# Two hybrid mixing layers with four gated channel groups and residual

A Trainium2 kernel in raw Bass, and a series of changes to it. Each change is traced through the code, then its result is given.

Each engine runs its own instruction stream with a loop over `DEPTH` = 2 layers, and every order between engines is a semaphore wait. The sync engine streams the weights as granules into four `raw` buffers. The scalar engine rounds each granule into `hi[r]`, the vector engine writes the remainder into `lo[r]`, and the tensor engine multiplies both parts into PSUM, using `loaded`, `rounded`, `split` and `multiplied` as the handshake. Between granules the engines work on the four groups D, C, B and A with transposes, scores, decays and gates, and the pool engine computes the inverse roots and rope tables. Semaphore counts run on across the layers, so `Signal.at(l, n)` adds `l * per_layer` to a count within a layer.

## The inputs

The reference program's inputs, by name, type and shape:

~~~text
x: float32 [1, 256, 2048]
norm_g: float32 [2, 2048]
w_in: float32 [2, 2048, 5984]
ret_norm_g: float32 [2, 512]
gla_wa2_f: float32 [2, 16, 256]
gla_ba_f: float32 [2, 256]
gla_wa2_b: float32 [2, 16, 256]
gla_ba_b: float32 [2, 256]
gla_norm_g: float32 [2, 512]
pool_w: float32 [2, 4, 128, 128]
pool_scale: float32 [2, 512]
mla_q_norm_g: float32 [2, 512]
mla_wq_b: float32 [2, 512, 768]
mla_kv_norm_g: float32 [2, 256]
mla_wkv_b: float32 [2, 256, 1024]
mla_qk_norm_q: float32 [2, 192]
mla_qk_norm_k: float32 [2, 192]
w_out: float32 [2, 2048, 2048]
~~~

## The kernel

This version passes the check below. Parts that the changes do not touch are left out, as marked.

~~~python
from contextlib import ExitStack
import concourse.bass as bass
from concourse import mybir
F32 = mybir.dt.float32
F32R = mybir.dt.float32r
I32 = mybir.dt.int32
ALU = mybir.AluOpType
ACT = mybir.ActivationFunctionType
AX_X = mybir.AxisListType.X
P = 128
D_MODEL, SEQ, DEPTH = 2048, 256, 2
MT = SEQ // P
KT = D_MODEL // P
GROUP_W = D_MODEL // 4
HEADS = 4
HD = GROUP_W // HEADS
GT = GROUP_W // P
EPS = 1e-6
GLA_DK, GLA_RANK, GLA_TAU, GLA_CHUNK = 64, 16, 16.0, 64
POOL_WINDOWS = (2, 4, 8, 16)
POOL_REACH = P + max(POOL_WINDOWS) // 2
NOPE, ROPE, Q_RANK, KV_RANK = 128, 64, 512, 256
QK_W = NOPE + ROPE
LAT_W = KV_RANK + 2 * GLA_RANK + ROPE
WA_ROW = 32
RING = 4
GRAN = 2 * 512
SLOT = {"D": 0, "C": GT, "B": 2 * GT, "A": 3 * GT}
STAGES = (
# ... lines 30 to 35 left out
PLAN = []
END = {}
# ... lines 38 to 41 left out
GRANULES = len(PLAN)
PER_RING = GRANULES // RING
assert GRANULES % RING == 0 and len(STAGES) % 2 == 0
STAGE_OF = {n_: s_ for s_, (n_, *_) in enumerate(STAGES)}
CONSTS, nc_ = {}, 0
for n_, w_ in (("ident", P), ("tri_f", P), ("tri_b", P), ("after", P), ("before", P),
               ("decay", HEADS * 3 * P), ("rcos", MT * HD // 2), ("rsin", MT * HD // 2),
               ("mcos", MT * ROPE // 2), ("msin", MT * ROPE // 2), ("mnsin", MT * ROPE // 2),
               ("band", 4 * MT * POOL_REACH)):
    CONSTS[n_] = (nc_, w_)
    nc_ += w_
CONST_W = nc_
G_NORM, G_Y, G_QN, G_KVN, G_QK = 0, KT, 2 * KT, 2 * KT + 4, 2 * KT + 6
GAIN_W = 2 * KT + 8
M_POOL, M_WA, M_ROPE = 0, GROUP_W, 2 * GROUP_W
MAT_W = 2 * GROUP_W + 2 * ROPE
class Signal:
    def __init__(self, sem, per_layer):
        self.sem, self.per_layer = sem, per_layer
    def at(self, l, n):
        return l * self.per_layer + n
def build(nc, x_in, stream, mats_in, gains_in, consts_in, out):
    with ExitStack() as ctx:
        def sb(name, shape, dt=F32):
            return ctx.enter_context(nc.sbuf_tensor(name, shape, dt))
        def signal(name, per_layer):
            return Signal(ctx.enter_context(nc.semaphore(name)), per_layer)
        raw = [sb(f"raw{r}", [P, GRAN]) for r in range(RING)]
        hi = [sb(f"hi{r}", [P, GRAN], F32R) for r in range(RING)]
        lo = [sb(f"lo{r}", [P, GRAN], F32R) for r in range(RING)]
        xT_hi = sb("xT_hi", [P, KT, SEQ], F32R)
        xT_lo = sb("xT_lo", [P, KT, SEQ], F32R)
        yT_hi = sb("yT_hi", [P, KT, SEQ], F32R)
        yT_lo = sb("yT_lo", [P, KT, SEQ], F32R)
        x = sb("x", [P, MT, D_MODEL])
        consts = sb("consts", [P, CONST_W])
        gains_all = sb("gains_all", [P, DEPTH * GAIN_W])
        gains = sb("gains", [P, GAIN_W])
        mats = sb("mats", [P, MAT_W])
# ... lines 81 to 88 left out
        stat = sb("stat", [P, 64])
        def const(name):
            at, w = CONSTS[name]
            return consts[:, at:at + w]
        def area(at, width, pattern=None, **sizes):
            v = work[:, at:at + width]
            return v.rearrange(pattern, **sizes) if pattern else v
# ... lines 96 to 130 left out
        def stats(n):
            at = [next(cols) for _ in range(n)][0]
            return stat[:, at:at + n]
        def stats_d(n):
            at = [next(cols_d) for _ in range(n)][0]
            return work[:, at:at + n]
        x_sq = stats(MT * 4).rearrange("p (m c) -> p m c", m=MT)
        x_ms, x_rs = stats(MT), stats(MT)
        lq_sq, lq_ms, lq_rs = stats(MT), stats(MT), stats(MT)
        lk_sq, lk_ms, lk_rs, kpe_sq = stats(MT), stats(MT), stats(MT), stats(MT)
        q_sq, q_rs, k_sq, k_rs = stats_d(8), stats_d(8), stats_d(8), stats_d(8)
        q_ms, k_ms = q_sq, k_sq
        top, neg_top, p_sum, p_inv = stats_d(8), stats_d(8), stats_d(8), stats_d(8)
        o_sq, o_ms, o_rs = stats(8), stats(8), stats(8)
        minus_half = stats(8)
        pair = [[ctx.enter_context(nc.psum_tensor(f"pair{a}{m}", [P, 512], F32)) for m in range(MT)]
                for a in range(2)]
        bank = [ctx.enter_context(nc.psum_tensor(f"bank{b}", [P, 512], F32)) for b in range(4)]
        loaded = [signal(f"loaded{r}", 16 * PER_RING) for r in range(RING)]
        rounded = [signal(f"rounded{r}", PER_RING) for r in range(RING)]
        split = [signal(f"split{r}", PER_RING) for r in range(RING)]
        multiplied = [signal(f"multiplied{r}", PER_RING) for r in range(RING)]
        taken = [signal(f"taken{a}", len(STAGES)) for a in range(2)]
        x_loaded = [signal(f"x_loaded{c}", 0) for c in range(4)]
        ident_loaded = signal("ident_loaded", 0)
        gains_loaded = signal("gains_loaded", 0)
        consts_loaded = signal("consts_loaded", 0)
        mats_loaded = signal("mats_loaded", 16)
        stored = signal("stored", 0)
        cleared = signal("cleared", 0)
        bits_ready = signal("bits_ready", 2)
        added = [signal(f"added{c}", MT) for c in range(4)]
        gains_ready = signal("gains_ready", 1)
        act_step = signal("act_step", 4)
        dve_step = signal("dve_step", 24)
        pool_step = signal("pool_step", 0)
        tabs_ready = signal("tabs_ready", 6)
        x_filled, xT_rounded, xT_ready = signal("x_filled", 8), signal("xT_rounded", KT), signal("xT_ready", KT)
        x_squared, x_ms_ready, x_rs_ready = signal("x_squared", 8), signal("x_ms_ready", 1), signal("x_rs_ready", 1)
        zq_ready, zlat_ready = signal("zq_ready", MT), signal("zlat_ready", MT)
        lq_squared, lq_ms_ready, lq_rs_ready = signal("lq_squared", MT), signal("lq_ms_ready", 1), signal("lq_rs_ready", 1)
        lk_squared, lk_ms_ready, lk_rs_ready = signal("lk_squared", 2 * MT), signal("lk_ms_ready", 1), signal("lk_rs_ready", 1)
        lq_filled, lqT_rounded, lqT_ready = signal("lq_filled", 2), signal("lqT_rounded", 4), signal("lqT_ready", 4)
        lk_filled, lkT_rounded, lkT_ready = signal("lk_filled", 1), signal("lkT_rounded", 2), signal("lkT_ready", 2)
# ... lines 175 to 180 left out
        ob_sq_read, oa_sq_read = signal("ob_sq_read", 2), signal("oa_sq_read", 2)
        q_scaled, k_scaled = signal("q_scaled", 1), signal("k_scaled", 1)
        q_turned, k_turned = signal("q_turned", 1), signal("k_turned", 1)
        tq_filled, qT_rounded, qT_ready = signal("tq_filled", 2), signal("qT_rounded", 2), signal("qT_ready", 2)
        tk_filled, kT_rounded, kT_ready = signal("tk_filled", 2), signal("kT_rounded", 2), signal("kT_ready", 2)
        tr_filled, qr_ready, krT_ready = signal("tr_filled", 2), signal("qr_ready", 2), signal("krT_ready", 1)
        sd_filled, top_ready, probs_ready = signal("sd_filled", 4), signal("top_ready", 4), signal("probs_ready", 8)
        inv_ready = signal("inv_ready", 1)
        pt_filled, probsT_ready, pv_done = signal("pt_filled", 4), signal("probsT_ready", 4), signal("pv_done", 4)
        yD_ready, yD_filled = signal("yD_ready", 8), signal("yD_filled", 2)
        yTD_rounded, yTD_ready = signal("yTD_rounded", 4), signal("yTD_ready", 4)
        u_ready, cp_filled, pooled_ready = signal("u_ready", MT), signal("cp_filled", 2), signal("pooled_ready", 2)
        cm_filled, yC_ready, yC_filled = signal("cm_filled", 2), signal("yC_ready", 2), signal("yC_filled", 2)
        yTC_rounded, yTC_ready = signal("yTC_rounded", 4), signal("yTC_ready", 4)
        zb_ready, v_b_ready = signal("zb_ready", MT), signal("v_b_ready", MT)
        la_filled, soft_ready, la_ready = signal("la_filled", 2), signal("soft_ready", 2), signal("la_ready", 2)
        cum_filled, e_ready = signal("cum_filled", 2), signal("e_ready", 4)
        rem_filled, e_rem_ready = signal("rem_filled", 2), signal("e_rem_ready", 2)
        tb_filled, q_b_ready, k_b_ready = signal("tb_filled", 2), signal("q_b_ready", 4), signal("k_b_ready", 2)
        k_dec_ready = signal("k_dec_ready", 4)
        sb_filled, picked_ready, score_b_ready = signal("sb_filled", 4), signal("picked_ready", 4), signal("score_b_ready", 2)
        kv_filled, kv_kept, state_ready = signal("kv_filled", 6), signal("kv_kept", 12), signal("state_ready", 8)
        ob_filled, ob_squared, ob_ms_ready, ob_rs_ready = (
            signal("ob_filled", 2), signal("ob_squared", 2), signal("ob_ms_ready", 1), signal("ob_rs_ready", 1))
        yB_ready, yB_filled = signal("yB_ready", 8), signal("yB_filled", 2)
        yTB_rounded, yTB_ready = signal("yTB_rounded", 4), signal("yTB_ready", 4)
        z_rq_ready, z_rk_ready, v_a_ready = signal("z_rq_ready", MT), signal("z_rk_ready", MT), signal("v_a_ready", MT)
        rq_turned, rk_turned = signal("rq_turned", 2), signal("rk_turned", 2)
        aq_filled, qT_a_ready = signal("aq_filled", 2), signal("qT_a_ready", 2)
        ak_filled, kT_a_ready = signal("ak_filled", 2), signal("kT_a_ready", 2)
        sa_filled, score_a_ready = signal("sa_filled", 4), signal("score_a_ready", 4)
        oa_filled, oa_squared, oa_ms_ready, oa_rs_ready = (
            signal("oa_filled", 2), signal("oa_squared", 2), signal("oa_ms_ready", 1), signal("oa_rs_ready", 1))
        yA_ready, yA_filled = signal("yA_ready", 8), signal("yA_filled", 2)
        yTA_rounded, yTA_ready = signal("yTA_rounded", 4), signal("yTA_ready", 4)
        def bcast(ap, axis, n):
            shape = list(ap.shape)
            assert shape[axis] == 1
            shape[axis] = n
            return ap.broadcast_to(shape)
        def per_head(s):
            return s.rearrange("p (m h o) -> p m h o", m=MT, o=1)
        block = ctx.enter_context(nc.Block())
        @block.sync
        def _(sp):
            with sp.Fori(0, DEPTH) as l:
                sp.wait_ge(cm_filled.sem, cm_filled.at(l, 0))
                sp.wait_ge(la_ready.sem, la_ready.at(l, 0))
                sp.dma_start(mats[:], mats_in[l]).then_inc(mats_loaded.sem, 16)
                with sp.Fori(0, PER_RING) as k:
                    for r in range(RING):
                        sp.wait_ge(split[r].sem, l * PER_RING + k)
                        sp.dma_start(raw[r][:], stream[l, k, r]).then_inc(loaded[r].sem, 16)
            for c in range(4):
                sp.wait_ge(added[c].sem, DEPTH * MT)
                sp.dma_start(out.rearrange("(m p) (c n) -> c p m n", p=P, c=4)[c],
                             x[:, :, c * 512:(c + 1) * 512]).then_inc(stored.sem, 16)
            sp.wait_ge(stored.sem, 64)
        @block.tensor
        def _(pe):
            pe.wait_ge(ident_loaded.sem, 16)
            ident = const("ident")
            with pe.Fori(0, DEPTH) as l:
                pos = [0]
                def wait(sig, n):
                    pe.wait_ge(sig.sem, sig.at(l, n))
                def granules(upto):
                    for j in range(pos[0], upto):
                        s, slots = PLAN[j]
                        name, width, src, base, n_slots, per = STAGES[s]
                        a, r = s % 2, j % RING
                        first = slots[0] == base
                        if first:
                            wait(taken[a], MT * (s // 2))
                        if name == "mq":
                            wait(xT_ready, slots[-1] + 1)
# ... lines 257 to 260 left out
                        if name == "out0" and slots[0] % GT == 0:
                            wait((yTD_ready, yTC_ready, yTB_ready, yTA_ready)[slots[0] // GT], 4)
                        wait(split[r], j // RING + 1)
                        t_hi, t_lo = (xT_hi, xT_lo) if src == "x" else (yT_hi, yT_lo)
                        for i, slot in enumerate(slots):
                            w_hi = hi[r][:, i * 512:i * 512 + width]
                            w_lo = lo[r][:, i * 512:i * 512 + width]
                            for m in range(MT):
# ... lines 269 to 274 left out
                                mm = nc.tensor.matmul(acc, a_lo, w_hi, start=False, stop=last)
                        mm.then_inc(multiplied[r].sem, 1)
                    pos[0] = upto
                def turn(b, tiles):
                    for i, tile in enumerate(tiles):
                        t = nc.tensor.transpose(bank[b][:, i * P:(i + 1) * P], tile, ident)
                    return t
                def turn_x(f):
                    turn(f % 4, [x[:, m, kt * P:(kt + 1) * P] for kt in (2 * f, 2 * f + 1)
                                 for m in range(MT)]).then_inc(x_filled.sem, 1)
                for f in range(8):
                    if f == 0:
                        wait(yA_ready, 0)
                    if f == 2:
                        wait(yTA_ready, 0)
                    if f >= 4:
                        wait(xT_ready, 2 * (f - 4) + 2)
                    if f % 2 == 0:
                        pe.wait_ge(x_loaded[f // 2].sem, 16)
                        wait(added[f // 2], 0)
                    turn_x(f)
                    if f == 5:
# ... lines 297 to 361 left out
                def turn_probs(h):
                    b = 2 + h % 2
                    if h < 2:
                        wait(probs_ready, 8)
                    else:
                        wait(probsT_ready, h - 1)
                    turn(b, [probs[:, m, h, j * P:(j + 1) * P] for j in range(MT)
                             for m in range(MT)]).then_inc(pt_filled.sem, 1)
                def times_v(h):
                    wait(probsT_ready, h + 1)
                    for m in range(MT):
                        for j in range(MT):
                            mm = nc.tensor.matmul(bank[m][:, h * HD:(h + 1) * HD],
                                                  probsT[:, h % 2, j, m * P:(m + 1) * P],
                                                  kv_sb[:, j, h, NOPE:NOPE + HD],
                                                  start=(h == 0 and j == 0), stop=(h == 3 and j == 1),
                                                  skip_group_check=True)
                    mm.then_inc(pv_done.sem, 1)
# ... lines 380 to 390 left out
                def turn_y(b0, y, filled):
                    for f in range(2):
                        turn(b0 + f, [y[:, m, kt * P:(kt + 1) * P] for kt in (2 * f, 2 * f + 1)
                                      for m in range(MT)]).then_inc(filled.sem, 1)
# ... lines 395 to 397 left out
                wait(u_ready, MT)
                pe.wait_ge(consts_loaded.sem, 16)
                band = const("band").rearrange("p (g s t) -> p g s t", g=4, s=MT)
                for f in range(2):
# ... lines 402 to 413 left out
                for m in range(MT):
                    for g in range(4):
                        mm = nc.tensor.matmul(bank[2 + m][:, g * P:(g + 1) * P],
                                              pooledT[:, g, m * P:(m + 1) * P],
                                              mats[:, M_POOL + g * P:M_POOL + (g + 1) * P],
                                              start=True, stop=True)
                    mm.then_inc(cm_filled.sem, 1)
                granules(63)
                wait(yC_ready, 2)
                turn_y(0, gate1, yC_filled)
                wait(aT_ready, 1)
                for m in range(MT):
                    nc.tensor.matmul(bank[2 + m][:], aT[:, m, :], mats[:, M_WA:M_WA + GROUP_W],
                                     start=True, stop=True).then_inc(la_filled.sem, 1)
                granules(68)
                wait(la_ready, 2)
                wait(yTC_ready, 4)
                for d, tri in enumerate(("tri_f", "tri_b")):
# ... lines 432 to 449 left out
                def scores_b(m):
                    for d in range(2):
                        if m == 0:
                            wait(e_rem_ready, d + 1)
                        for f in range(2):
                            mm = nc.tensor.matmul(
                                bank[(2 + 2 * m + d) % 4][:, f * SEQ:(f + 1) * SEQ],
                                e_neg[:, d, f, m * P:(m + 1) * P],
                                q_heads[:, d, f, :, m * P:(m + 1) * P], start=True, stop=True)
                        mm.then_inc(sb_filled.sem, 1)
                wait(q_b_ready, 4)
                wait(k_b_ready, 2)
# ... lines 462 to 464 left out
                def outer_kv(n, b, m, c, d):
                    for a in range(2):
                        mm = nc.tensor.matmul(bank[b][:, a * SEQ:(a + 1) * SEQ],
                                              k_dec[:, c, d, a * P:(a + 1) * P],
                                              v_b[:, m, a * SEQ:(a + 1) * SEQ], start=True, stop=True)
                    mm.then_inc(kv_filled.sem, 1)
                wait(v_b_ready, MT)
                wait(k_dec_ready, 2)
                wait(picked_ready, 3)
                outer_kv(0, 2, 0, 0, 0)
                outer_kv(1, 3, 0, 1, 0)
                outer_kv(2, 0, 0, 1, 1)
                granules(78)
                wait(k_dec_ready, 4)
                wait(picked_ready, 4)
                outer_kv(3, 1, 1, 0, 0)
                wait(kv_kept, 4)
                outer_kv(4, 2, 1, 1, 1)
                outer_kv(5, 3, 1, 0, 1)
                granules(82)
                wait(score_b_ready, 2)
                wait(state_ready, 8)
                wait(kv_kept, 12)
# ... lines 488 to 545 left out
                granules(109)
                wait(yA_ready, 8)
                turn_y(2, gate1, yA_filled)
                granules(GRANULES)
        @block.scalar
        def _(act):
            act.dma_start(const("ident"), consts_in[:, 0:P]).then_inc(ident_loaded.sem, 16)
            act.dma_start(gains_all[:], gains_in).then_inc(gains_loaded.sem, 16)
            for c in range(4):
                act.dma_start(x[:, :, c * 512:(c + 1) * 512],
                              x_in.rearrange("(m p) (c n) -> c p m n", p=P, c=4)[c]).then_inc(x_loaded[c].sem, 16)
            act.dma_start(consts[:, P:], consts_in[:, P:]).then_inc(consts_loaded.sem, 16)
            def square_x(c):
                for m in range(MT):
                    nc.scalar.activation(bank_free_scratch(m), x[:, m, c * 512:(c + 1) * 512], ACT.Square,
                                         accum_out=x_sq[:, m, c:c + 1]).then_inc(x_squared.sem, 1)
            def bank_free_scratch(m):
                return gate0[:, m, :]
            for c in range(3):
                act.wait_ge(x_loaded[c].sem, 16)
                if c > 0:
                    act.wait_ge(x_squared.sem, 2 * c)
                square_x(c)
            with act.Fori(0, DEPTH) as l:
                pos, step = [0], [0]
                def wait(sig, n):
                    act.wait_ge(sig.sem, sig.at(l, n))
                def splits(upto):
                    for j in range(pos[0], upto):
                        r = j % RING
                        wait(loaded[r], 16 * (j // RING + 1))
                        wait(multiplied[r], j // RING)
                        per, width = len(PLAN[j][1]), STAGES[PLAN[j][0]][1]
                        cut = [t[r][:].rearrange("p (i n) -> p i n", i=2)[:, 0:per, 0:width] for t in (hi, raw)]
                        nc.scalar.activation(cut[0], cut[1], ACT.Copy).then_inc(rounded[r].sem, 1)
                    pos[0] = upto
                def chained(ins):
                    step[0] += 1
                    ins.then_inc(act_step.sem, 1)
                    wait(act_step, step[0])
                def stage_done(name):
                    wait(multiplied[(END[name] - 1) % RING], (END[name] - 1) // RING + 1)
                def take(name, dst, rs, ready, func=ACT.Copy, cols=512):
                    stage_done(name)
                    a = STAGE_OF[name] % 2
                    for m in range(MT):
                        nc.scalar.activation(dst(m), pair[a][m][:, 0:cols], func,
                                             scale=rs[:, m:m + 1]).then_inc(ready.sem, 1)
                    wait(ready, take_n[name])
                    for m in range(MT):
                        act.sem_inc(taken[a].sem, 1)
                take_n = {"mq": 2, "lat": 2, "mg": 2, "wq0": 2, "wq1": 4, "wkv0": 2, "wkv1": 4, "pv": 2,
                          "pg": 2, "gqk": 2, "gv": 2, "gg": 4, "rq": 2, "rk": 2, "rv": 2, "rg": 4}
                def round_tiles(f0, filled, rounded_, dst, b0, gain, n_banks=2, slot0=0):
                    for f in range(n_banks):
                        wait(filled, f0 + f + 1)
                        for i in range(2):
                            kt = 2 * f + i
                            nc.scalar.activation(dst[:, slot0 + kt, :], bank[(b0 + f) % 4][:, i * SEQ:(i + 1) * SEQ],
                                                 ACT.Copy, scale=gains[:, gain + kt:gain + kt + 1]
                                                 ).then_inc(rounded_.sem, 1)
# ... lines 607 to 610 left out
                splits(6)
                wait(added[3], 0)
                act.wait_ge(x_loaded[3].sem, 16)
                wait(x_squared, 6)
                square_x(3)
# ... lines 616 to 634 left out
                if True:
                    act.wait_ge(cleared.sem, 5)
                nc.scalar.activation(aT[32:64, :, :], bank[3][32:64, 0:MT * P].rearrange("p (m t) -> p m t", m=MT),
                                     ACT.Copy).then_inc(aT_ready.sem, 1)
# ... lines 639 to 678 left out
                wait(tr_filled, 1)
                act.wait_ge(cleared.sem, 5)
                for i in range(2):
                    nc.scalar.activation(q_heads[64 * i:64 * i + 64, 0, :, i, :],
# ... lines 683 to 711 left out
                for m in range(MT):
                    wait(la_filled, m + 1)
                    chained(nc.scalar.activation(la[:, m, :], bank[2 + m][:], ACT.Abs))
                for m in range(MT):
                    chained(nc.scalar.activation(la[:, m, :], la[:, m, :], ACT.Exp, scale=-1.0))
                for m in range(MT):
                    nc.scalar.activation(la[:, m, :], la[:, m, :], ACT.Ln, bias=1.0).then_inc(soft_ready.sem, 1)
                splits(66)
                take("gv", lambda m: v_b[:, m, :], x_rs, v_b_ready)
# ... lines 721 to 734 left out
                def keep(n, b, d, t):
                    wait(kv_filled, n + 1)
                    for i in range(2):
                        nc.scalar.activation(
                            state[64 * i:64 * i + 64, d, t, :, :],
                            bank[b][64 * i:64 * i + 64, :].rearrange("p (a e) -> p a e", a=2)[:, :, i * HD:(i + 1) * HD],
                            ACT.Copy).then_inc(kv_kept.sem, 1)
# ... lines 742 to 748 left out
                splits(82)
                wait(yC_filled, 2)
                take("rq", lambda m: gate1[:, m, :], x_rs, z_rq_ready)
                splits(84)
# ... lines 753 to 779 left out
                take("rg", lambda m: gate1[:, m, :], x_rs, gate1_ready, func=ACT.Silu)
                splits(111)
                round_tiles(0, yA_filled, yTA_rounded, yT_hi, 2, G_Y + SLOT["A"], slot0=SLOT["A"])
                for c in range(3):
                    splits(114 + 8 * c)
                    wait(added[c], MT)
                    act.wait_ge(x_squared.sem, x_squared.at(l, 8 + 2 * c))
                    square_x(c)
                splits(GRANULES)
                assert step[0] == act_step.per_layer, step[0]
        @block.vector
        def _(dve):
            with dve.Fori(0, DEPTH) as l:
                pos, step = [0], [0]
                def wait(sig, n):
                    dve.wait_ge(sig.sem, sig.at(l, n))
                def splits(upto):
                    for j in range(pos[0], upto):
                        r = j % RING
                        wait(rounded[r], j // RING + 1)
                        per, width = len(PLAN[j][1]), STAGES[PLAN[j][0]][1]
                        cut = [t[r][:].rearrange("p (i n) -> p i n", i=2)[:, 0:per, 0:width] for t in (lo, raw, hi)]
                        nc.vector.tensor_tensor(cut[0], cut[1], cut[2].bitcast(F32), ALU.subtract
                                                ).then_inc(split[r].sem, 1)
                    pos[0] = upto
                def chained(ins):
                    step[0] += 1
                    ins.then_inc(dve_step.sem, 1)
                    wait(dve_step, step[0])
                def lo_tiles(rounded_, ready, dst_hi, dst_lo, b0, gain, n_banks=2, slot0=0, r0=0):
                    for f in range(n_banks):
                        wait(rounded_, r0 + 2 * f + 2)
                        for i in range(2):
                            kt = 2 * f + i
                            nc.vector.scalar_tensor_tensor(
                                out=dst_lo[:, slot0 + kt, :], in0=bank[(b0 + f) % 4][:, i * SEQ:(i + 1) * SEQ],
                                scalar=gains[:, gain + kt:gain + kt + 1], in1=dst_hi[:, slot0 + kt, :].bitcast(F32),
                                op0=ALU.mult, op1=ALU.subtract).then_inc(ready.sem, 1)
                def mean_square(sq, ms, width, ready):
                    nc.vector.tensor_scalar(ms, sq, 1.0 / width, EPS, ALU.mult, ALU.add).then_inc(ready.sem, 1)
                dve.wait_ge(gains_loaded.sem, 16)
                wait(yTA_rounded, 0)
                nc.vector.tensor_copy(gains[:], gains_all[:, bass.ds(l * GAIN_W, GAIN_W)]).then_inc(gains_ready.sem, 1)
                splits(4)
                wait(gains_ready, 1)
                for f in range(0, 8, 2):
                    lo_tiles(xT_rounded, xT_ready, xT_hi, xT_lo, f % 4, G_NORM + 2 * f, slot0=2 * f, r0=2 * f)
                splits(8)
                wait(x_squared, 8)
                chained(nc.vector.tensor_reduce(x_ms, x_sq, AX_X, ALU.add))
                mean_square(x_ms, x_ms, D_MODEL, x_ms_ready)
                splits(12)
                wait(lq_squared, MT)
                mean_square(lq_sq, lq_ms, Q_RANK, lq_ms_ready)
                splits(13)
                lo_tiles(lqT_rounded, lqT_ready, yT_hi, yT_lo, 0, G_QN, slot0=SLOT["B"])
                dve.wait_ge(consts_loaded.sem, 16)
                wait(score_b_ready, 0)
                for d, tri in enumerate(("tri_f", "tri_b")):
                    nc.vector.tensor_scalar(keep_bits[:, d, :], const(tri), -1.0, None, ALU.mult
                                            ).then_inc(bits_ready.sem, 1)
                splits(20)
                wait(lk_squared, 2 * MT)
                mean_square(lk_sq, lk_ms, KV_RANK, lk_ms_ready)
                splits(21)
                lo_tiles(lkT_rounded, lkT_ready, yT_hi, yT_lo, 2, G_KVN, n_banks=1, slot0=SLOT["A"])
                splits(31)
                wait(q_squared, 1)
                nc.vector.tensor_reduce(q_sq[:, 0:HEADS], sq_d.rearrange("p (h c) -> p h c", h=HEADS), AX_X,
                                        ALU.add).then_inc(q_sq_read.sem, 1)
                splits(33)
                wait(q_squared, 2)
                nc.vector.tensor_reduce(q_sq[:, HEADS:], sq_d.rearrange("p (h c) -> p h c", h=HEADS), AX_X,
# ... lines 853 to 870 left out
                nc.vector.tensor_tensor(kv_sb[:, :, :, 0:NOPE], kv_sb[:, :, :, 0:NOPE], bcast(per_head(k_rs), 3, NOPE),
                                        ALU.mult).then_inc(k_scaled.sem, 1)
                splits(38)
                wait(q_scaled, 1)
                wait(tabs_ready, 6)
                half = ROPE // 2
                def table(which, part, n):
                    return bcast(rope_tab[:, which, part].rearrange("p m (o c) -> p m o c", o=1), 2, n)
# ... lines 879 to 892 left out
                nc.vector.tensor_tensor(kr[:], bcast(kpe[:].rearrange("p m (o c) -> p m o c", o=1), 2, HEADS),
                                        bcast(per_head(k_rs), 3, ROPE), ALU.mult).then_inc(k_turned.sem, 1)
                def lo_pair(rounded_, ready, b0, slot0, gain):
                    for f in range(2):
                        wait(rounded_, f + 1)
                        at = slice(slot0 + 2 * f, slot0 + 2 * f + 2)
                        nc.vector.scalar_tensor_tensor(
                            out=yT_lo[:, at, :].rearrange("p h t -> p (h t)"), in0=bank[b0 + f][:],
                            scalar=gains[:, gain:gain + 1],
                            in1=yT_hi[:, at, :].rearrange("p h t -> p (h t)").bitcast(F32),
                            op0=ALU.mult, op1=ALU.subtract).then_inc(ready.sem, 1)
                splits(40)
                lo_pair(qT_rounded, qT_ready, 0, SLOT["B"], G_QK)
# ... lines 906 to 920 left out
                def keep_probsT(h):
                    wait(pt_filled, h + 1)
                    if h >= 2:
                        wait(pv_done, h - 1)
                    nc.vector.tensor_copy(probsT[:, h % 2].rearrange("p j t -> p (j t)"), bank[2 + h % 2][:]
                                          ).then_inc(probsT_ready.sem, 1)
# ... lines 927 to 935 left out
                def gated(b, y, m, scales, ready):
                    for h in range(HEADS):
                        at = slice(h * HD, (h + 1) * HD)
                        nc.vector.scalar_tensor_tensor(
                            out=y[:, m, at], in0=bank[b][:, at], scalar=scales[:, m * HEADS + h:m * HEADS + h + 1],
                            in1=y[:, m, at], op0=ALU.mult, op1=ALU.mult).then_inc(ready.sem, 1)
                for m in range(MT):
                    gated(m, gate0, m, p_inv, yD_ready)
# ... lines 944 to 947 left out
                for m in range(MT):
                    wait(cm_filled, m + 1)
                    nc.vector.tensor_tensor(gate1[:, m, :], bank[2 + m][:], gate1[:, m, :], ALU.mult
                                            ).then_inc(yC_ready.sem, 1)
                splits(65)
                lo_tiles(yTC_rounded, yTC_ready, yT_hi, yT_lo, 0, G_Y + SLOT["C"], slot0=SLOT["C"])
                for m in range(MT):
                    wait(soft_ready, m + 1)
                    nc.vector.scalar_tensor_tensor(out=la[:, m, :], in0=bank[2 + m][:], scalar=0.0, in1=la[:, m, :],
                                                   op0=ALU.min, op1=ALU.subtract).then_inc(la_ready.sem, 1)
                splits(72)
                wait(tb_filled, 1)
# ... lines 960 to 968 left out
                for d in range(2):
                    nc.vector.tensor_tensor(e_neg[:, d].rearrange("p f t -> p (f t)"), bank[1][:],
                                            e_neg[:, d].rearrange("p f t -> p (f t)"), ALU.mult
                                            ).then_inc(k_b_ready.sem, 1)
                def decay_k(m):
                    for c in range(2):
                        rows = slice(64 * c, 64 * c + 64)
                        nc.vector.tensor_tensor(k_dec[rows, c], bcast(zb[rows, m, 1:2, :], 1, 2), e_rem[rows, m],
                                                ALU.mult).then_inc(k_dec_ready.sem, 1)
                splits(75)
                wait(e_rem_ready, 2)
                dve.wait_ge(cleared.sem, 5)
                decay_k(0)
                wait(bits_ready, 2)
                def pick(m):
                    for d, dst in enumerate((score_b[:, m], picked)):
                        wait(sb_filled, 2 * m + d + 1)
                        if m == 1 and d == 1:
                            wait(score_b_ready, 1)
                        nc.vector.tensor_tensor(
                            dst.bitcast(I32), bank[(2 + 2 * m + d) % 4][:].rearrange("p (h i) -> p h i", h=HEADS).bitcast(I32),
                            bcast(keep_bits[:, d:d + 1, :], 1, HEADS), ALU.bitwise_and).then_inc(picked_ready.sem, 1)
                    wait(picked_ready, 2 * m + 2)
                    nc.vector.tensor_tensor(score_b[:, m], score_b[:, m], picked[:], ALU.add
                                            ).then_inc(score_b_ready.sem, 1)
                splits(76)
                pick(0)
# ... lines 996 to 1001 left out
                for t in (1, 2):
                    for d in range(2):
                        edge = GLA_CHUNK * (t + 1) - 1 if d == 0 else GLA_CHUNK * (3 - t)
                        for a in range(2):
                            if t == 2:
                                wait(state_ready, 2 * d + a + 1)
                            nc.vector.scalar_tensor_tensor(
                                out=state[:, d, t, a, :], in0=state[:, d, t - 1, a, :],
                                scalar=e_pos[:, d, a, edge:edge + 1], in1=state[:, d, t, a, :],
                                op0=ALU.mult, op1=ALU.add).then_inc(state_ready.sem, 1)
                def head_squares(sq, m, squared, read):
                    wait(squared, m + 1)
                    nc.vector.tensor_reduce(o_sq[:, m * HEADS:(m + 1) * HEADS], sq.rearrange("p (h c) -> p h c", h=HEADS),
                                            AX_X, ALU.add).then_inc(read.sem, 1)
# ... lines 1016 to 1025 left out
                    def tab(name, n):
                        return bcast(const(name).rearrange("p (m o c) -> p m o c", m=MT, o=1), 2, n)
# ... lines 1028 to 1071 left out
                for c in range(4):
                    splits(min(114 + 8 * c, GRANULES))
                    j = END[f"out{c}"] - 1
                    wait(multiplied[j % RING], j // RING + 1)
                    for m in range(MT):
                        at = x[:, m, c * 512:(c + 1) * 512]
                        nc.vector.tensor_tensor(at, pair[STAGE_OF[f"out{c}"] % 2][m][:], at, ALU.add
                                                ).then_inc(added[c].sem, 1)
                    wait(added[c], MT)
                    for m in range(MT):
                        dve.sem_inc(taken[STAGE_OF[f"out{c}"] % 2].sem, 1)
                assert step[0] == dve_step.per_layer, step[0]
        @block.gpsimd
        def _(pool):
            pool.memset(minus_half, -0.5).then_inc(cleared.sem, 1)
            pool.memset(aT[:], 0.0).then_inc(cleared.sem, 1)
            pool.memset(q_heads[:], 0.0).then_inc(cleared.sem, 1)
            pool.memset(k_dec[:], 0.0).then_inc(cleared.sem, 1)
            pool.wait_ge(cleared.sem, 4)
            pool.memset(aT[64:65, :, :], 1.0).then_inc(cleared.sem, 1)
            with pool.Fori(0, DEPTH) as l:
                def wait(sig, n):
                    pool.wait_ge(sig.sem, sig.at(l, n))
                def rsqrt(ms, rs, ms_ready, rs_ready):
                    wait(ms_ready, 1)
                    n = ms.shape[1]
                    pool.tensor_tensor(rs, ms, minus_half[:, 0:n], ALU.pow).then_inc(rs_ready.sem, 1)
                pool.wait_ge(cleared.sem, 5)
                pool.wait_ge(consts_loaded.sem, 16)
                rsqrt(x_ms, x_rs, x_ms_ready, x_rs_ready)
                wait(mats_loaded, 16)
                half = ROPE // 2
                mcos, msin, mnsin = (const(n).rearrange("p (m c) -> p m c", m=MT) for n in ("mcos", "msin", "mnsin"))
                for w in range(2):
                    g = mats[:, M_ROPE + w * ROPE:M_ROPE + (w + 1) * ROPE]
                    g0 = bcast(g[:, 0:half].rearrange("p (o c) -> p o c", o=1), 1, MT)
                    g1 = bcast(g[:, half:].rearrange("p (o c) -> p o c", o=1), 1, MT)
                    gm = bcast(g.rearrange("p (o a c) -> p o a c", o=1, a=2), 1, MT)
                    cm = bcast(mcos.rearrange("p m (o c) -> p m o c", o=1), 2, 2)
                    pool.tensor_tensor(rope_tab[:, w, 0].rearrange("p m (a c) -> p m a c", a=2), gm, cm, ALU.mult
                                       ).then_inc(tabs_ready.sem, 1)
                    pool.tensor_tensor(rope_tab[:, w, 1, :, 0:half], g1, mnsin, ALU.mult).then_inc(tabs_ready.sem, 1)
                    pool.tensor_tensor(rope_tab[:, w, 1, :, half:], g0, msin, ALU.mult).then_inc(tabs_ready.sem, 1)
                rsqrt(lq_ms, lq_rs, lq_ms_ready, lq_rs_ready)
                rsqrt(lk_ms, lk_rs, lk_ms_ready, lk_rs_ready)
                rsqrt(q_ms, q_rs, q_ms_ready, q_rs_ready)
                rsqrt(k_ms, k_rs, k_ms_ready, k_rs_ready)
                rsqrt(o_ms, o_rs, ob_ms_ready, ob_rs_ready)
                rsqrt(o_ms, o_rs, oa_ms_ready, oa_rs_ready)
# ... lines 1121 to 1123 left out
    def put(name, value):
        at, w = CONSTS[name]
        c[:, at:at + w] = np.asarray(value, np.float64).reshape(P, w)
# ... lines 1127 to 1142 left out
    def angles(dim):
        inv = (1.0 / (np.float32(10000.0) ** (np.arange(0, dim, 2, dtype=np.float32) / np.float32(dim)))).astype(np.float32)
        a = (np.arange(SEQ, dtype=np.float32)[:, None] * inv[None, :]).astype(np.float64)
        return a.reshape(MT, P, dim // 2).transpose(1, 0, 2)
# ... lines 1147 to 1187 left out
    def columns(v):
        return v.reshape(-1, P).T
# ... lines 1190 to 1207 left out
def kernel(**inputs):
    import numpy as np
    import concourse.bacc as bacc
    from concourse.bass_utils import run_bass_kernel_spmd
    arrays = lay_out({n: np.asarray(v) for n, v in inputs.items()})
    arrays = {n: np.ascontiguousarray(v) for n, v in arrays.items()}
    nc = bacc.Bacc("TRN2", target_bir_lowering=False, num_devices=1)
    args = [nc.dram_tensor(n, v.shape, F32, kind="ExternalInput").ap() for n, v in arrays.items()]
    out = nc.dram_tensor("out", (SEQ, D_MODEL), F32, kind="ExternalOutput").ap()
    build(nc, *args, out)
    result = run_bass_kernel_spmd(nc, [arrays], core_ids=[0])
    return result.results[0]["out"].reshape(1, SEQ, D_MODEL)
~~~

## The check

Each version is built for the chip and then run in the instruction-level simulator with its race detector on. The run must end, and the outputs must be finite and agree with the reference within bounds. A version can fail by a data race (a PSUM bank conflict among them), a semaphore race, a deadlock, NaN or inf, wrong values, a read of memory that it has not written, or a refusal by the build. The simulator fills memory that was never written with NaN and refuses most reads of bytes that still belong to an earlier tile.

## Change 1, to the kernel above

This one passes the check and is taken as given; a later change starts from it.

~~~diff
--- before.py
+++ after.py
@@ -789,6 +789,10 @@
                 assert step[0] == act_step.per_layer, step[0]
         @block.vector
         def _(dve):
+            dve.wait_ge(consts_loaded.sem, 16)
+            for d, tri in enumerate(("tri_f", "tri_b")):
+                nc.vector.tensor_scalar(keep_bits[:, d, :], const(tri), -1.0, None, ALU.mult).then_inc(bits_ready.sem, 1)
+            dve.wait_ge(bits_ready.sem, 2)
             with dve.Fori(0, DEPTH) as l:
                 pos, step = [0], [0]
                 def wait(sig, n):
@@ -833,11 +837,6 @@
                 mean_square(lq_sq, lq_ms, Q_RANK, lq_ms_ready)
                 splits(13)
                 lo_tiles(lqT_rounded, lqT_ready, yT_hi, yT_lo, 0, G_QN, slot0=SLOT["B"])
-                dve.wait_ge(consts_loaded.sem, 16)
-                wait(score_b_ready, 0)
-                for d, tri in enumerate(("tri_f", "tri_b")):
-                    nc.vector.tensor_scalar(keep_bits[:, d, :], const(tri), -1.0, None, ALU.mult
-                                            ).then_inc(bits_ready.sem, 1)
                 splits(20)
                 wait(lk_squared, 2 * MT)
                 mean_square(lk_sq, lk_ms, KV_RANK, lk_ms_ready)
@@ -979,7 +978,6 @@
                 wait(e_rem_ready, 2)
                 dve.wait_ge(cleared.sem, 5)
                 decay_k(0)
-                wait(bits_ready, 2)
                 def pick(m):
                     for d, dst in enumerate((score_b[:, m], picked)):
                         wait(sb_filled, 2 * m + d + 1)
~~~

## Change 2, to the kernel above

~~~diff
--- before.py
+++ after.py
@@ -56,16 +56,16 @@
 M_POOL, M_WA, M_ROPE = 0, GROUP_W, 2 * GROUP_W
 MAT_W = 2 * GROUP_W + 2 * ROPE
 class Signal:
-    def __init__(self, sem, per_layer):
-        self.sem, self.per_layer = sem, per_layer
+    def __init__(self, sem, per_layer, primed):
+        self.sem, self.per_layer, self.primed = sem, per_layer, primed
     def at(self, l, n):
-        return l * self.per_layer + n
+        return l * self.per_layer + (n + self.primed)
 def build(nc, x_in, stream, mats_in, gains_in, consts_in, out):
     with ExitStack() as ctx:
         def sb(name, shape, dt=F32):
             return ctx.enter_context(nc.sbuf_tensor(name, shape, dt))
-        def signal(name, per_layer):
-            return Signal(ctx.enter_context(nc.semaphore(name)), per_layer)
+        def signal(name, per_layer, primed=0):
+            return Signal(ctx.enter_context(nc.semaphore(name)), per_layer, primed)
         raw = [sb(f"raw{r}", [P, GRAN]) for r in range(RING)]
         hi = [sb(f"hi{r}", [P, GRAN], F32R) for r in range(RING)]
         lo = [sb(f"lo{r}", [P, GRAN], F32R) for r in range(RING)]
@@ -148,9 +148,9 @@
         bank = [ctx.enter_context(nc.psum_tensor(f"bank{b}", [P, 512], F32)) for b in range(4)]
         loaded = [signal(f"loaded{r}", 16 * PER_RING) for r in range(RING)]
         rounded = [signal(f"rounded{r}", PER_RING) for r in range(RING)]
-        split = [signal(f"split{r}", PER_RING) for r in range(RING)]
-        multiplied = [signal(f"multiplied{r}", PER_RING) for r in range(RING)]
-        taken = [signal(f"taken{a}", len(STAGES)) for a in range(2)]
+        split = [signal(f"split{r}", PER_RING, primed=1) for r in range(RING)]
+        multiplied = [signal(f"multiplied{r}", PER_RING, primed=1) for r in range(RING)]
+        taken = [signal(f"taken{a}", len(STAGES), primed=1) for a in range(2)]
         x_loaded = [signal(f"x_loaded{c}", 0) for c in range(4)]
         ident_loaded = signal("ident_loaded", 0)
         gains_loaded = signal("gains_loaded", 0)
@@ -159,7 +159,7 @@
         stored = signal("stored", 0)
         cleared = signal("cleared", 0)
         bits_ready = signal("bits_ready", 2)
-        added = [signal(f"added{c}", MT) for c in range(4)]
+        added = [signal(f"added{c}", MT, primed=1) for c in range(4)]
         gains_ready = signal("gains_ready", 1)
         act_step = signal("act_step", 4)
         dve_step = signal("dve_step", 24)
@@ -190,15 +190,15 @@
         yD_ready, yD_filled = signal("yD_ready", 8), signal("yD_filled", 2)
         yTD_rounded, yTD_ready = signal("yTD_rounded", 4), signal("yTD_ready", 4)
         u_ready, cp_filled, pooled_ready = signal("u_ready", MT), signal("cp_filled", 2), signal("pooled_ready", 2)
-        cm_filled, yC_ready, yC_filled = signal("cm_filled", 2), signal("yC_ready", 2), signal("yC_filled", 2)
+        cm_filled, yC_ready, yC_filled = signal("cm_filled", 2, primed=1), signal("yC_ready", 2), signal("yC_filled", 2)
         yTC_rounded, yTC_ready = signal("yTC_rounded", 4), signal("yTC_ready", 4)
         zb_ready, v_b_ready = signal("zb_ready", MT), signal("v_b_ready", MT)
-        la_filled, soft_ready, la_ready = signal("la_filled", 2), signal("soft_ready", 2), signal("la_ready", 2)
+        la_filled, soft_ready, la_ready = signal("la_filled", 2), signal("soft_ready", 2), signal("la_ready", 2, primed=1)
         cum_filled, e_ready = signal("cum_filled", 2), signal("e_ready", 4)
         rem_filled, e_rem_ready = signal("rem_filled", 2), signal("e_rem_ready", 2)
         tb_filled, q_b_ready, k_b_ready = signal("tb_filled", 2), signal("q_b_ready", 4), signal("k_b_ready", 2)
         k_dec_ready = signal("k_dec_ready", 4)
-        sb_filled, picked_ready, score_b_ready = signal("sb_filled", 4), signal("picked_ready", 4), signal("score_b_ready", 2)
+        sb_filled, picked_ready, score_b_ready = signal("sb_filled", 4), signal("picked_ready", 4), signal("score_b_ready", 2, primed=1)
         kv_filled, kv_kept, state_ready = signal("kv_filled", 6), signal("kv_kept", 12), signal("state_ready", 8)
         ob_filled, ob_squared, ob_ms_ready, ob_rs_ready = (
             signal("ob_filled", 2), signal("ob_squared", 2), signal("ob_ms_ready", 1), signal("ob_rs_ready", 1))
@@ -211,8 +211,8 @@
         sa_filled, score_a_ready = signal("sa_filled", 4), signal("score_a_ready", 4)
         oa_filled, oa_squared, oa_ms_ready, oa_rs_ready = (
             signal("oa_filled", 2), signal("oa_squared", 2), signal("oa_ms_ready", 1), signal("oa_rs_ready", 1))
-        yA_ready, yA_filled = signal("yA_ready", 8), signal("yA_filled", 2)
-        yTA_rounded, yTA_ready = signal("yTA_rounded", 4), signal("yTA_ready", 4)
+        yA_ready, yA_filled = signal("yA_ready", 8, primed=1), signal("yA_filled", 2)
+        yTA_rounded, yTA_ready = signal("yTA_rounded", 4, primed=1), signal("yTA_ready", 4, primed=1)
         def bcast(ap, axis, n):
             shape = list(ap.shape)
             assert shape[axis] == 1
@@ -229,15 +229,17 @@
                 sp.dma_start(mats[:], mats_in[l]).then_inc(mats_loaded.sem, 16)
                 with sp.Fori(0, PER_RING) as k:
                     for r in range(RING):
-                        sp.wait_ge(split[r].sem, l * PER_RING + k)
+                        sp.wait_ge(split[r].sem, split[r].at(l, k))
                         sp.dma_start(raw[r][:], stream[l, k, r]).then_inc(loaded[r].sem, 16)
             for c in range(4):
-                sp.wait_ge(added[c].sem, DEPTH * MT)
+                sp.wait_ge(added[c].sem, added[c].at(DEPTH, 0))
                 sp.dma_start(out.rearrange("(m p) (c n) -> c p m n", p=P, c=4)[c],
                              x[:, :, c * 512:(c + 1) * 512]).then_inc(stored.sem, 16)
             sp.wait_ge(stored.sem, 64)
         @block.tensor
         def _(pe):
+            for sig in (*multiplied, cm_filled):
+                pe.sem_inc(sig.sem, 1)
             pe.wait_ge(ident_loaded.sem, 16)
             ident = const("ident")
             with pe.Fori(0, DEPTH) as l:
@@ -555,6 +557,8 @@
                 act.dma_start(x[:, :, c * 512:(c + 1) * 512],
                               x_in.rearrange("(m p) (c n) -> c p m n", p=P, c=4)[c]).then_inc(x_loaded[c].sem, 16)
             act.dma_start(consts[:, P:], consts_in[:, P:]).then_inc(consts_loaded.sem, 16)
+            for sig in (*taken, yTA_rounded):
+                act.sem_inc(sig.sem, 1)
             def square_x(c):
                 for m in range(MT):
                     nc.scalar.activation(bank_free_scratch(m), x[:, m, c * 512:(c + 1) * 512], ACT.Square,
@@ -789,6 +793,8 @@
                 assert step[0] == act_step.per_layer, step[0]
         @block.vector
         def _(dve):
+            for sig in (*split, *added, yA_ready, yTA_ready, la_ready, score_b_ready):
+                dve.sem_inc(sig.sem, 1)
             with dve.Fori(0, DEPTH) as l:
                 pos, step = [0], [0]
                 def wait(sig, n):
~~~

The change gives `Signal` a `primed` offset that `at` adds, marks a set of semaphores `primed=1`, and increments each once before the layer loops. Two things are to be checked: whether every wait on a primed semaphore, in `Signal.at` form or on `.sem` directly, counts the extra one, and whether each priming increment is issued before its engine's first wait that could depend on it.

`Signal.at` returns `l * self.per_layer + (n + self.primed)`, and each engine's `wait` helper calls `sig.at(l, n)`. A helper wait for n on a primed semaphore asks for n + 1, and the semaphore carries one extra, so the same working instruction releases it. The sync engine waits on `.sem` directly: `cm_filled.at(l, 0)` and `la_ready.at(l, 0)` already use `at`, the load wait becomes `split[r].at(l, k)`, which is `l * PER_RING + k + 1`, and the last becomes `added[c].at(DEPTH, 0)` = 4 + 1 = 5. That is the extra one plus all four additions, so both final writes of `x` are covered.

Waits that asked for 0 in layer 0 now ask for 1. Twenty semaphores are marked. The tensor engine raises five (`*multiplied, cm_filled`) before `pe.wait_ge(ident_loaded.sem, 16)`. The scalar engine raises three (`*taken, yTA_rounded`) after DMA starts only, before its `x_loaded` wait. The vector engine raises twelve ahead of its loop as its first instructions. Each of the twenty is raised without a wait in front, so no engine's first wait depends on another's.

Verdict: it passes the check.

Result: the version passed the check.

## Change 3, on top of change 1

~~~diff
--- before.py
+++ after.py
@@ -158,7 +158,7 @@
         mats_loaded = signal("mats_loaded", 16)
         stored = signal("stored", 0)
         cleared = signal("cleared", 0)
-        bits_ready = signal("bits_ready", 2)
+        bits_ready = signal("bits_ready", 0)
         added = [signal(f"added{c}", MT) for c in range(4)]
         gains_ready = signal("gains_ready", 1)
         act_step = signal("act_step", 4)
@@ -837,6 +837,11 @@
                 mean_square(lq_sq, lq_ms, Q_RANK, lq_ms_ready)
                 splits(13)
                 lo_tiles(lqT_rounded, lqT_ready, yT_hi, yT_lo, 0, G_QN, slot0=SLOT["B"])
+                dve.wait_ge(consts_loaded.sem, 16)
+                wait(score_b_ready, 0)
+                for d, tri in enumerate(("tri_f", "tri_b")):
+                    nc.vector.tensor_scalar(keep_bits[:, d, :], const(tri), -1.0, None, ALU.mult
+                                            ).then_inc(bits_ready.sem, 1)
                 splits(20)
                 wait(lk_squared, 2 * MT)
                 mean_square(lk_sq, lk_ms, KV_RANK, lk_ms_ready)
~~~

The change restores the per-layer computation of `keep_bits` beside the one ahead of the loop, and sets the `per_layer` of `bits_ready` to 0. Two things are to be checked: whether each layer's writes of `keep_bits` are complete before `pick` reads them, and whether the write ahead of the loop is ordered against every other access to the bytes of `keep_bits`.

In each layer the restored writes stand between `splits(13)` and `splits(20)`. Granule 13's subtract follows them and raises `split[1]`; the tensor engine's granule 13 waits for it and raises `multiplied[1]`; the scalar engine's granule 17 waits for that and raises `rounded[1]`; the vector engine's granule 17 waits for that. Its queue is strict FIFO, so it has waited past both writes long before `splits(76)` and `pick(0)`. Layer 1's writes follow `wait(score_b_ready, 0)`, a count of 2, after layer 0's picks.

The early write needs `consts_loaded`, a transfer the scalar engine issues with no wait in front. The direct `dve.wait_ge(bits_ready.sem, 2)` does not use `per_layer`, and it completes both halves before the loop's rewrites and reads on the same engine. Meanwhile the pool engine fills `aT`, `q_heads` and `k_dec`, and `square_x` fills `gate0`. `gated` and `decay_k(0)` write `gate0` and `k_dec` between a layer's masks and `pick(0)`, and the once-cleared parts of `aT` and `q_heads` are read after those masks. Shared bytes would already spoil the kernel's values.

Verdict: it passes the check.

Result: the version passed the check.

## Change 4, to the kernel above

~~~diff
--- before.py
+++ after.py
@@ -979,7 +979,6 @@
                 wait(e_rem_ready, 2)
                 dve.wait_ge(cleared.sem, 5)
                 decay_k(0)
-                wait(bits_ready, 2)
                 def pick(m):
                     for d, dst in enumerate((score_b[:, m], picked)):
                         wait(sb_filled, 2 * m + d + 1)
~~~

The change removes `wait(bits_ready, 2)`, which stood between `decay_k(0)` and the definition of `pick`. Two things are to be checked: whether some other wait on the vector engine ensures that both `tensor_scalar` writes of `keep_bits` are complete before `pick(0)` reads them, and whether the next layer's writes of `keep_bits` come after the last `pick` has read it.

Both `tensor_scalar` writes stand between `splits(13)` and `splits(20)`. In layer 0 the subtract of granule 13 follows them and raises `split[1]` to 4. The tensor engine's granule 13 waits for that and raises `multiplied[1]` to 4. The scalar engine's granule 17 waits for `17 // 4` = 4 there and raises `rounded[1]` to 5, and the vector engine's granule 17 waits for 5. Inside `splits(20)` the engine has thus waited on an instruction of its own that follows both writes. Its queue is strict FIFO, so both writes are complete by then. `pick(0)` stands behind `splits(76)`, so it reads finished masks. Layer 1 shifts each count by `PER_RING`.

`pick(m)` does two `ALU.bitwise_and` reads of `keep_bits`, then `wait(picked_ready, 2 * m + 2)`, then the add that raises `score_b_ready`. A layer gives two such increments. Layer 1's writes follow `wait(score_b_ready, 0)`, a count of 2, so all four reads of layer 0 are complete before the masks are written again.

Verdict: it passes the check.

Result: the version passed the check.

## Change 5, on top of change 2

~~~diff
--- before.py
+++ after.py
@@ -190,15 +190,15 @@
         yD_ready, yD_filled = signal("yD_ready", 8), signal("yD_filled", 2)
         yTD_rounded, yTD_ready = signal("yTD_rounded", 4), signal("yTD_ready", 4)
         u_ready, cp_filled, pooled_ready = signal("u_ready", MT), signal("cp_filled", 2), signal("pooled_ready", 2)
-        cm_filled, yC_ready, yC_filled = signal("cm_filled", 2, primed=1), signal("yC_ready", 2), signal("yC_filled", 2)
+        cm_filled, yC_ready, yC_filled = signal("cm_filled", 2), signal("yC_ready", 2), signal("yC_filled", 2)
         yTC_rounded, yTC_ready = signal("yTC_rounded", 4), signal("yTC_ready", 4)
         zb_ready, v_b_ready = signal("zb_ready", MT), signal("v_b_ready", MT)
-        la_filled, soft_ready, la_ready = signal("la_filled", 2), signal("soft_ready", 2), signal("la_ready", 2, primed=1)
+        la_filled, soft_ready, la_ready = signal("la_filled", 2), signal("soft_ready", 2), signal("la_ready", 2)
         cum_filled, e_ready = signal("cum_filled", 2), signal("e_ready", 4)
         rem_filled, e_rem_ready = signal("rem_filled", 2), signal("e_rem_ready", 2)
         tb_filled, q_b_ready, k_b_ready = signal("tb_filled", 2), signal("q_b_ready", 4), signal("k_b_ready", 2)
         k_dec_ready = signal("k_dec_ready", 4)
-        sb_filled, picked_ready, score_b_ready = signal("sb_filled", 4), signal("picked_ready", 4), signal("score_b_ready", 2, primed=1)
+        sb_filled, picked_ready, score_b_ready = signal("sb_filled", 4), signal("picked_ready", 4), signal("score_b_ready", 2)
         kv_filled, kv_kept, state_ready = signal("kv_filled", 6), signal("kv_kept", 12), signal("state_ready", 8)
         ob_filled, ob_squared, ob_ms_ready, ob_rs_ready = (
             signal("ob_filled", 2), signal("ob_squared", 2), signal("ob_ms_ready", 1), signal("ob_rs_ready", 1))
~~~

The change drops `primed=1` from `cm_filled`, `la_ready` and `score_b_ready`, and keeps the increments of all three ahead of the layer loops. Two things are to be checked: whether the vector engine's `wait(cm_filled, m + 1)` implies that the matmuls into `bank[2 + m]` are complete, and whether the tensor engine's `wait(la_ready, 2)` implies that both halves of `la` are written.

`cm_filled` starts at 1 from `pe.sem_inc`, and with no `primed` the vector engine's `wait(cm_filled, m + 1)` asks for 1 at m = 0 in layer 0. In its loop the tensor engine raises the count with `mm.then_inc(cm_filled.sem, 1)`, after four matmuls into `bank[2 + m]`, and the first of these makes it 2. The wait at m = 0 therefore passes on the early increment alone. The multiplication by `gate1` can read `bank[2]` before the group is written, and the tensor engine then writes that bank with nothing from this wait between them. The Trainium skill, "PSUM — Partial Sum Buffer", says the hardware does not arbitrate two engines in one bank and quadrant, so the fault is real on a chip.

`wait(la_ready, 2)` also passes one increment early. The early increment and the write of `la[:, 0, :]` make 2, so `la[:, 1, :]` is not covered by this wait; `granules(68)` ahead of it waits for granule 65's `split[1]`, which follows both writes. The wait is met later: on the vector engine the `la` writes follow the `gate1` multiplications, and on the tensor engine that wait follows `wait(yC_ready, 2)`. The unordered use of `bank[2]` comes first.

Verdict: it fails with a data race.

Result: the version failed with a data race.

~~~text
PsumBankConflict: PSUM bank conflict (core 0): PE WRITE(bank2) and the earlier DVE READ(bank2) both use PSUM bank 6, partitions 0-31, and nothing orders them: the earlier instruction is DVE instruction #140 and engine PE is only synchronized with DVE instructions through #137. Two engines may not access one 2048-byte PSUM bank within the same 32-partition quadrant at the same time, reads included and whether or not their bytes overlap (here partitions 0-127 on DVE and 0-127 on PE): the bank is one single-ported RAM per partition and the hardware does not arbitrate. On trn2 the NEFF runs to completion and NRT reports TRAINIUM_NC_ERROR_TYPE_PSUM_COLLISION (NRT_EXEC_COMPLETED_WITH_ERR, code 1004), a colliding read can return corrupted data and a colliding Activation or DVE write is mostly dropped; measured for every pairing of a PE write, an Activation read or write and a DVE read or write in one block, clean across quadrants and across banks. Order the two with a semaphore wait, or put them on different banks. (neuron-cc's scheduler fences such pairs, in a pass concourse does not run; Tile serializes the accesses to each PSUM bank.)
[cut]
~~~
